# A change to a kernel

A Trainium2 kernel in raw Bass. Each change is traced through the code before it is run; then its result is given, and at the end why.

## The inputs

From the reference program:

~~~python
D_MODEL = 1024
BATCH = 1
SEQ = 256
DEPTH = 1
D_MIX = D_MODEL
ATTN_HEADS = 8
ATTN_HD = 64
ATTN_W = ATTN_HEADS * ATTN_HD
MOBA_BLOCK = 256
MOBA_TOPK = 3
Q_BLOCK = 128
REC_HEADS = 4
REC_DK = 128
REC_DV = 128
REC_W = REC_HEADS * REC_DK
REC_VW = REC_HEADS * REC_DV
REC_CHUNK = 64
PEER_HEADS = 8
PEER_NKEYS = 128
PEER_N = PEER_NKEYS * PEER_NKEYS
PEER_DKEY = 256
PEER_TOPK = 16
PEER_TOKEN_BLOCK = 128
NORM_EPS = 1e-6
IN_WIDTHS = [ATTN_W, ATTN_W, ATTN_W, REC_W, REC_W, REC_VW, REC_VW]
IN_COLS = sum(IN_WIDTHS)
IN_SPLITS = [int(c) for c in np.cumsum(IN_WIDTHS)[:-1]]
DEPTH_2 = 2
CHUNK = 64
HEAD_DIM = 64
CONV_WIDTH = D_MODEL // 2
LRU_WIDTH = D_MODEL // 2
CONV_GROUPS = CONV_WIDTH // HEAD_DIM
LRU_HEADS = LRU_WIDTH // HEAD_DIM
SHORT_CONV_K = 3
LRU_CONV_K = 4
RG_C = 8.0
SB_HEADS = D_MODEL // HEAD_DIM
D_FF = ((8 * D_MODEL // 3 + 255) // 256) * 256
N_MOD = 6
EPS = 1e-6
_drawn_inputs = setup_inputs
def setup_inputs(seed=0):
    out = dict(first_inputs(seed))
    for name, value in second_inputs(seed + 1).items():
        if name != "x":
            out[name + "_2"] = value
    return out
def setup_inputs(seed=0):
    import zlib
    import numpy as np
    out = dict(_drawn_inputs(seed))
    spreads = {}
    factors = {'norm2_g': 4.53,
     'l0_mix_norm_2': 5.714,
     'l0_conv_b_b_2': 64.0,
     'l0_rg_a_b_2': 200.0,
     'l0_rg_x_b_2': 200.0,
     'l0_ffn_norm_2': 43.364,
     'l1_mix_norm_2': 200.0,
     'l1_q_norm_2': 200.0,
     'l1_k_norm_2': 200.0,
     'l1_ffn_norm_2': 53.483}
    for name, (base, spread) in spreads.items():
        noise = np.random.default_rng([zlib.crc32(name.encode()), seed]).standard_normal(out[name].shape)
        drawn = base * np.exp(spread * noise) if base else spread * noise
        out[name] = __import__('jax').numpy.asarray(drawn.astype(out[name].dtype))
    for name, factor in factors.items():
        out[name] = (out[name] * factor).astype(out[name].dtype)
    return out
~~~

## The kernel

This version passes the check below. Parts that the changes do not touch are left out, as marked.

~~~python
from contextlib import ExitStack
import numpy as np
import concourse.bass as bass
from concourse import mybir
F32 = mybir.dt.float32
F32R = mybir.dt.float32r
I32 = mybir.dt.int32
U32 = mybir.dt.uint32
ALU = mybir.AluOpType
ACT = mybir.ActivationFunctionType
AX = mybir.AxisListType
P = 128
D = 1024
T = 256
KT = D // P
# ... lines 16 to 19 left out
SLOTS = PH * TOPK
FF = 2816
FU = FF // P
# ... lines 23 to 25 left out
NEG = -1e30
LAYERS = [("inproj", 14), ("outproj", 4), ("peerq", 8), ("l0in", 10), ("l0out", 4),
          ("ffn0", FU), ("qkv", 12), ("l1out", 4), ("ffn1", FU)]
UNIT0, UNITS = {}, {}
_at = 0
for _name, _n in LAYERS:
    UNIT0[_name], UNITS[_name] = _at, _n
# ... lines 33 to 36 left out
ADA_OPS = 64
# ... lines 38 to 55 left out
MCOL_AT = [5 * 512, 6 * 512, 5 * 512]
# ... lines 57 to 68 left out
def build(nc, xT, cols_d, w_d, alibi_d, masks_d, ident_d, tri_d, blk_d, sbmask_d, iota_d, subk_d, rg_d,
          u_d, v_d, out):
    with ExitStack() as ctx:
        def sb(name, shape, dt=F32):
            return ctx.enter_context(nc.sbuf_tensor(name, shape, dt))
# ... lines 74 to 76 left out
        bank = [psum[:, 512 * i:512 * i + 512] for i in range(8)]
# ... lines 78 to 81 left out
        NORM = bank[7]
# ... lines 83 to 86 left out
        hT = sb("hT", [P, KT, T])
        sq = sb("sq", [P, KT, T])
        rstd = sb("rstd", [P, T])
        lnv = sb("lnv", [P, T])
# ... lines 91 to 93 left out
        mcol = sb("mcol", [P, 96])
        gain = sb("gain", [P, 4, 8])
        silc = sb("silc", [P, 8])
        small = sb("small", [P, 64])
        S = {}
# ... lines 99 to 101 left out
        arena = first.enter_context(nc.sbuf_tensor("arena", [P, ARENA], F32))
        def place(base, items, on=arena):
            at, arena = base, on
            for name, shape, *dt in items:
                n = int(np.prod(shape))
                v = arena[:, at:at + n]
                if dt:
                    v = v.bitcast(dt[0])
                if len(shape) == 2:
                    v = v.rearrange("p (a b) -> p a b", b=shape[1])
                elif len(shape) == 3:
                    v = v.rearrange("p (a b c) -> p a b c", b=shape[1], c=shape[2])
                S[name] = v
                at += n
            assert at <= on.shape[1], (at, items[0][0])
            return at
# ... lines 118 to 133 left out
        sq_flat = sq[:, :, :].rearrange("p a b -> p (a b)")
# ... lines 135 to 145 left out
        xh = sb("xh", [P, KT, T])
        second = sb("second", [P, 12544])
        for n, shape in [(f"{n}{i}", [P, 256]) for i in (0, 1) for n in ("fh", "fl")] + \
                        [("yh", [P, KT, T]), ("yl", [P, KT, T])] + \
                        [(f"{n}{i}", [P, 1024]) for i in (0, 1) for n in ("dhi", "dlo")] + [("xl", [P, KT, T])] + \
                        [(f"{n}{i}", [P, 2048]) for i in (0, 1) for n in ("whi", "wlo")]:
# ... lines 152 to 168 stand in the diff
            return ap.bitcast(F32R)
        def col(name, i=0, n=1):
            return cols[:, COL[name][0] + i:COL[name][0] + i + n]
        x_in = sem("x_in")
# ... lines 173 to 176 left out
        unit_done = sem("unit_done")
# ... lines 178 to 181 left out
        norm_sq, norm_sum, norm_rs, norm_out = (sem(n) for n in (
            "norm_sq", "norm_sum", "norm_rs", "norm_out"))
        h_new = sem("h_new")
# ... lines 185 to 198 left out
        silc_ready, ada_mac, mcol_ps, mcol_ready, lam_a, lam_b = (sem(n) for n in (
            "silc_ready", "ada_mac", "mcol_ps", "mcol_ready", "lam_a", "lam_b"))
        ada_in = [sem(f"ada_in{i}") for i in range(ADA_RING)]
        ada_in_late = [sem(f"ada_in_late{i}") for i in range((ADA_OPS - ADA_LATE) // 2)]
# ... lines 203 to 207 left out
        w_hi, w_lo, d_hi, d_lo, x_hi, x_lo, f_full, f_hi, f_lo = (sem(n) for n in (
# ... lines 209 to 213 left out
        class Order:
            def __init__(self, eng, s):
                self.eng, self.s, self.n = eng, s, 0
            def mark(self, ins):
                ins.then_inc(self.s, 1)
                self.n += 1
                return self.n
            def wait(self, n=None):
                self.eng.wait_ge(self.s, self.n if n is None else n)
        H_MIX, H_F, H_L0, H_FFN0, H_L1, H_FINAL = 4, 20, 28, 36, 44, 52
        def wait_unit_out(eng, g, it=0):
            for name, base, per in (("outproj", 0, 1), ("l0out", H_F, 2), ("l1out", H_FFN0, 2)):
                if UNIT0[name] <= g < UNIT0[name] + UNITS[name]:
                    eng.wait_ge(h_new, base + per * (g - UNIT0[name] + 1))
                    return
            for f in (0, 1):
                j = g - UNIT0[f"ffn{f}"]
                if 0 <= j < FU:
                    eng.wait_ge(f_full, it * 4 + (FU * f + j + 1))
# ... lines 233 to 263 left out
        def _(sp):
# ... lines 265 to 267 left out
            def load_ada(upto):
                for i in range(ada_next[0], min(upto, ADA_OPS)):
                    if i == 3:
                        sp.wait_ge(norm_sum, 1)
# ... lines 272 to 279 left out
            def wait_slot(g, it=0):
# ... lines 281 to 283 left out
                if b >= SPLIT0:
                    for f, k in (("ffn0", 0), ("ffn1", 1)):
                        if UNIT0[f] <= b < UNIT0[f] + FU:
                            sp.wait_ge(d_lo, it * 4 + (b - UNIT0[f] + 1 + FU * k))
# ... lines 288 to 292 left out
                sp.wait_ge(unit_done, it * 4 + (b + 1))
            sp.dma_start(cols[:, :], cols_d).then_inc(x_in, 16)
            sp.dma_start(hT[:, :, :], xT).then_inc(x_in, 16)
# ... lines 296 to 305 left out
            sp.wait_ge(unit_done, SPLIT0)
            sp.wait_ge(mcol_ps, 16)
# ... lines 308 to 317 left out
            sp.wait_ge(h_new, H_FINAL)
            sp.dma_start(out, hT[:, :, :]).then_inc(stored, 16)
            sp.wait_ge(stored, 16)
        @block.gpsimd
        def _(pool):
# ... lines 323 to 330 left out
            seq.wait()
            pool.wait_ge(hg_f, 4)
            g.tensor_scalar(flat(S["kk"]), flat(S["fT"]), -1.0, 1.0, ALU.mult, ALU.add).then_inc(hg_kk, 1)
# ... lines 334 to 348 left out
            pool.wait_ge(h_new, H_MIX)
# ... lines 350 to 374 left out
            for i in range(ADA_OPS):
                if i >= ADA2_RING:
                    pool.wait_ge(ada_mac, ADA_OPS + i - ADA2_RING + 1)
# ... lines 378 to 384 stand in the diff
            pool.wait_ge(late_in, 64)
            for h in range(SBH):
                pool.wait_ge(z_w, h + 1)
# ... lines 388 to 390 left out
        @block.scalar
        def _(act):
            a = nc.scalar
# ... lines 394 to 419 stand in the diff
                    act.wait_ge(unit_done, it * 4 + (g - 1))
                a.activation(r32(S[f"whi{g % 2}"]), slot(g, 0, 2048), ACT.Copy).then_inc(w_hi, 1)
            def split_down(f, j, it=0):
                g = UNIT0[f"ffn{f}"] + j
                if j >= 2:
                    act.wait_ge(ffn_used, it * 4 + down_done(f, j - 2))
                a.activation(r32(S[f"dhi{j % 2}"]), slot(g, 2048, 3072), ACT.Copy).then_inc(d_hi, 1)
            def read_unit(g, fn, dst, **kw):
                act.wait_ge(unit_done, g + 1)
# ... lines 429 to 432 left out
            a.activation(silc[:, :], col("c", 0, 8), ACT.Silu).then_inc(silc_ready, 1)
# ... lines 434 to 438 left out
            a.activation(small[:, 8:12], small[:, 4:8], ACT.Sigmoid).then_inc(lam_b, 1)
            load_log_exp()
            act.wait_ge(hg_f, 4)
            a.activation(flat(S["lf"]), flat(S["fT"]), ACT.Ln).then_inc(hg_lf, 1)
            def level_exp(i):
                act.wait_ge(hg_d, 2 * i + 2)
                a.activation(flat(S[f"D{i % 2}"]), flat(S[f"D{i % 2}"]), ACT.Exp).then_inc(hg_e, 1)
# ... lines 446 to 476 left out
            for tt in range(TT):
# ... lines 478 to 480 left out
                a.activation(flat(S["osq"]), bank[2 + tt][:, :], ACT.Square).then_inc(rec_ss, 1)
            act.wait_ge(rec_var, 2)
            seq.mark(a.activation(S["osm"][:, 40:48], S["osm"][:, 32:40], ACT.Ln, scale=1.0 / P, bias=col("eps")))
            seq.wait()
            a.activation(S["osm"][:, 48:56], S["osm"][:, 40:48], ACT.Exp, scale=-0.5).then_inc(rec_rs, 1)
            for tt in range(TT):
                act.wait_ge(rec_t, tt + 1)
                for h in range(RH):
                    a.activation(S["cat"][:, 4 + h, tt * P:(tt + 1) * P], bank[4 + tt][:, h * P:(h + 1) * P],
                                 ACT.Copy, scale=col("recg", h)).then_inc(rec_cat, 1)
# ... lines 491 to 506 left out
            seq.wait()
            a.activation(small[:, 28:32], small[:, 24:28], ACT.Ln, bias=col("one")).then_inc(lam_b, 1)
            def gate_exp(gp):
# ... lines 510 to 512 left out
                a.activation(g3, g3, ACT.Exp).then_inc(gate_e, 1)
# ... lines 514 to 517 left out
            def diag(c, n):
# ... lines 519 to 521 left out
                a.activation(S["diag"][:, c % DIAGS, :], ident[:, :], ACT.Copy,
                             scale=S["wts"][:, n // SLOTS, n % SLOTS:n % SLOTS + 1]).then_inc(diag_ready, 1)
# ... lines 524 to 526 left out
            def tail_square(tt):
                for half in range(2):
                    act.wait_ge(t_add, 2 * tt + half + 1)
                    a.activation(sq[:, 4 * half:4 * half + 4, own(tt)], hT[:, 4 * half:4 * half + 4, own(tt)],
                                 ACT.Square).then_inc(t_sq, 1)
            def tail_first(tt):
                act.wait_ge(t_sum, tt + 1)
                seq.mark(a.activation(lnv[:, own(tt)], TAIL[:, own(tt)], ACT.Ln, scale=1.0 / D, bias=col("eps")))
                seq.wait()
                a.activation(lnv[:, own(1 - tt)], lnv[:, own(tt)], ACT.Exp, scale=-1.0).then_inc(t_rr, 1)
                a.activation(rstd[:, own(tt)], lnv[:, own(tt)], ACT.Exp, scale=-0.5).then_inc(t_rr, 1)
            def tail_second(tt):
# ... lines 539 to 541 left out
                seq.wait()
                a.activation(lnv[:, own(1 - tt)], lnv[:, own(tt)], ACT.Exp, scale=-0.5).then_inc(t_r2, 1)
            def tail_high(tt):
                for k in range(KT):
                    act.wait_ge(t_y, 8 * tt + k + 1)
                    if tt == 0 and k == 0:
                        act.wait_ge(unit_done, SPLIT0)
                        act.wait_ge(hn_t, 4)
                    a.activation(r32(xh[:, k, own(tt)]), sq[:, k, own(tt)], ACT.Identity, bias=mcol[:, k:k + 1]
                                 ).then_inc(x_hi, 1)
            gate_exp(0)
            gelu(0)
            for c, n in enumerate(V_PE):
# ... lines 555 to 567 left out
                if n in (190, 196):
                    if n == 190:
                        act.wait_ge(idx_ready, len(BATCH))
                        act.wait_ge(mcol_ps, 16)
# ... lines 572 to 582 left out
            for j in range(2):
                act.wait_ge(unit_done, G0 + j + 1)
# ... lines 585 to 595 left out
            for b in range(8):
                act.wait_ge(rg_ps, b // 2 + 1)
                dst = S["rT"] if b < 4 else S["iT"]
                a.activation(dst[:, b % 4, :], bank[2 + b // 2][:, 256 * (b % 2):256 * (b % 2) + 256], ACT.Sigmoid,
                             bias=col("ba" if b < 4 else "bx", b % 4)).then_inc(rg_sig, 1)
# ... lines 601 to 611 left out
            a.activation(flat(S["l1"]), flat(S["tT"]), ACT.Ln, scale=2.0).then_inc(lru_l, 1)
            a.activation(flat(S["l2"]), flat(S["tT"]), ACT.Ln, bias=col("one")).then_inc(lru_l, 1)
            split(G0 + 9)
            act.wait_ge(lru_d, 1)
            a.activation(flat(S["l1"]), flat(S["l1"]), ACT.Exp, scale=0.5).then_inc(lru_s, 1)
            split(G0 + 10)
            act.wait_ge(cat0_full, 1)
            a.activation(r32(flat(S["cat0h"][:, 4:8, :])), flat(S["hs"]), ACT.Copy).then_inc(cat0_hi, 1)
            wait_unit_out(act, G0 + 8)
# ... lines 621 to 631 stand in the diff
                def hidden(j, u, it):
                    act.wait_ge(unit_done, it * 4 + (G0 + u + 1))
                    if not isinstance(j, int) or j >= 2:
                        act.wait_ge(f_full, it * 4 + (n0 + u - 1))
                    a.activation(S[f"sg{u % 2}"], bank[(G0 + u) % 2][:, 0:256], ACT.Silu).then_inc(ffn_silu, 1)
                    act.wait_ge(f_full, it * 4 + (n0 + u + 1))
                    if not isinstance(j, int) or j >= 2:
                        act.wait_ge(ffn_used, it * 4 + down_done(f, u - 2))
                    a.activation(r32(S[f"fh{u % 2}"]), S[f"fa{u % 2}"], ACT.Copy).then_inc(f_hi, 1)
                def body(j, u, it):
                    hidden(j, u, it)
                    split(G0 + u + 2, it)
                    split_down(f, u + 2, it)
                body(0, 0, 0)
                body(1, 1, 0)
                looped(act, 2, FU - 4, body)
                for j in range(FU - 4, FU):
                    hidden(j, j, 0)
                    if j < FU - 2:
                        split(G0 + j + 2)
                        split_down(f, j + 2)
# ... lines 653 to 659 stand in the diff
                a.activation(S["rsh"][:, i, :], bank[2 + i % 2][:, :], ACT.Ln, scale=1.0 / HD, bias=col("eps")
                             ).then_inc(qk_ln, 1)
            for i in range(8):
                dst = flat((S["qT"] if i < 4 else S["kT"])[:, 2 * (i % 4):2 * (i % 4) + 2, :])
                read_unit(G0 + i, ACT.Copy, dst)
                split(G0 + i + 2)
# ... lines 666 to 668 left out
                a.activation(S["sqh"][:, i % 2, :], dst, ACT.Square).then_inc(qk_sq, 1)
# ... lines 670 to 672 left out
            for c in range(4):
                read_unit(G0 + 8 + c, ACT.Copy, S["vrow"][:, :, 256 * c:256 * c + 256])
                split(G0 + 10 + c)
                for i in (2 * c, 2 * c + 1):
                    act.wait_ge(qk_ln, i + 1)
                    a.activation(S["rsh"][:, i, :], S["rsh"][:, i, :], ACT.Exp, scale=-0.5).then_inc(qk_rs, 1)
            def z_first(h):
# ... lines 680 to 682 left out
                seq.wait()
                seq.mark(a.activation(S[f"ez{b}"], S[f"az{b}"], ACT.Exp, scale=-1.0))
                seq.wait()
                if h >= 2:
                    act.wait_ge(z_sp, h - 1)
                a.activation(S[f"lz{b}"], S[f"ez{b}"], ACT.Ln, bias=col("one")).then_inc(z_ln, 1)
            def z_second(h):
# ... lines 690 to 692 left out
                a.activation(S[f"wz{h % 2}"], S[f"ls{h % 2}"], ACT.Exp).then_inc(z_w, 1)
            def z_copy(pr):
                act.wait_ge(z_o, 2 * pr + 2)
                a.activation(r32(S["oTh"][:, pr, :]), bank[6 + pr % 2][:, 0:256], ACT.Copy).then_inc(z_out, 1)
            for h in range(SBH + 3):
                if h < SBH:
                    z_first(h)
                if 0 <= h - 1 < SBH:
# ... lines 701 to 711 stand in the diff
            v = nc.vector
            seq = Order(dve, dve_seq)
            def norm(n, gains, dst):
                dve.wait_ge(norm_rs, n + 1)
                for k in range(KT):
                    v.scalar_tensor_tensor(dst[:, k, :], hT[:, k, :], gains[:, k:k + 1], rstd[:, :],
# ... lines 718 to 728 stand in the diff
                                ALU.subtract).then_inc(w_lo, 1)
            def split_down(f, j, it=0):
                g, n = UNIT0[f"ffn{f}"] + j, FU * f + j
                dve.wait_ge(d_hi, it * 4 + (n + 1))
                v.tensor_tensor(r32(S[f"dlo{j % 2}"]), slot(g, 2048, 3072), S[f"dhi{j % 2}"],
                                ALU.subtract).then_inc(d_lo, 1)
            ada_next = [0]
            def ada_ops(upto):
                for i in range(ada_next[0], upto):
                    layer, j = i // ADA_OPS, i % ADA_OPS
                    k = j % 8
                    if layer:
                        w, acc = ada2_slot[j % ADA2_RING], ada2_acc[j // 8]
                        dve.wait_ge(ada2_in[j % ADA2_RING], 16 * (j // ADA2_RING + 1))
                    else:
                        (w, landed_ada, count), acc = ada_slot(j), ada_acc[j // 8]
                        dve.wait_ge(landed_ada, count)
                    if i == 0:
                        dve.wait_ge(silc_ready, 1)
                    if k == 0:
                        v.tensor_scalar(acc, w, silc[:, k:k + 1], None, ALU.mult).then_inc(ada_mac, 1)
                    else:
                        dve.wait_ge(ada_mac, i)
                        v.scalar_tensor_tensor(acc, w, silc[:, k:k + 1], acc, ALU.mult, ALU.add).then_inc(ada_mac, 1)
                ada_next[0] = max(ada_next[0], upto)
            def modulation(ps, lo, hi):
                seq.mark(v.tensor_tensor(mcol[:, lo:hi], psum[:, ps:ps + hi - lo], col("adab", lo, hi - lo), ALU.add))
                seq.wait()
                for i, (n, c) in enumerate((("mix0", 8), ("ffng0", 32), ("mix1", 56), ("ffng1", 80))):
                    if lo <= c < hi:
                        seq.mark(v.scalar_tensor_tensor(gain[:, i, :], mcol[:, c:c + 8], 1.0, col(n, 0, 8),
                                                        ALU.add, ALU.mult))
                seq.wait()
            def read_unit(g, dst):
                dve.wait_ge(unit_done, g + 1)
                v.tensor_copy(dst, bank[g % 2][:, :]).then_inc(unit_out[g % 2], 1)
            dve.wait_ge(x_in, 48)
            v.tensor_tensor(small[:, 4:8], col("lb", 0, 4), col("lb", 4, 4), ALU.subtract).then_inc(lam_a, 1)
            v.tensor_scalar(small[:, 16:20], col("lam", 0, 4), -1.0, None, ALU.mult).then_inc(dve_seq, 1)
            seq.n += 1
            seq.wait()
            v.tensor_tensor(small[:, 20:24], small[:, 16:20], col("lam", 0, 4), ALU.max).then_inc(lam_a, 1)
# ... lines 771 to 774 left out
            seq.wait()
            wait_unit_out(dve, 2)
            wait_unit_out(dve, 3)
            for h in range(RH):
                v.tensor_scalar(S["fT"][:, h, :], S["fT"][:, h, :], small[:, 12 + h:13 + h], small[:, 8 + h:9 + h],
                                ALU.mult, ALU.add).then_inc(hg_f, 1)
            seq.mark(v.memset(flat(S["D1"]), 1.0))
            seq.wait()
# ... lines 783 to 788 left out
            def level_diff(i):
# ... lines 790 to 795 left out
                v.tensor_tensor(Dd[:, :, 0, :], ref, cum[:, :, 0, :], ALU.subtract).then_inc(hg_d, 1)
                v.tensor_tensor(Dd[:, :, 1, :], cum[:, :, 1, :], ref, ALU.subtract).then_inc(hg_d, 1)
# ... lines 798 to 809 left out
            def at_logits(i):
# ... lines 811 to 814 left out
                v.tensor_tensor(S[f"L{b}"], bank[4][:, :], S["alibi"][:, i, :], ALU.add).then_inc(at_l, 1)
# ... lines 816 to 821 left out
                seq.wait()
                v.tensor_scalar(m, m, -1.0, None, ALU.mult).then_inc(at_mx, 1)
            def at_norm(i):
# ... lines 825 to 830 left out
                seq.wait()
# ... lines 832 to 834 left out
            def at_store(i):
                dve.wait_ge(at_o, i + 1)
                p0 = 64 * (i % 2)
                if i < 4:
                    c = 2 * (i // 2)
                    v.tensor_copy(S["cat"][p0:p0 + 64, c:c + 2, P:T],
                                  bank[6][p0:p0 + 64, 0:T].rearrange("p (a t) -> p a t", a=2)).then_inc(at_cat, 1)
# ... lines 842 to 846 left out
            for u in range(4, 14):
                if u in (6, 7):
                    read_unit(u, flat(S["ka"][:, 2 * (u - 6):2 * (u - 6) + 2, :]))
                if u in (8, 9, 10, 11):
                    c = u % 2
                    dst = S["va"] if u < 10 else S["irow"]
                    dve.wait_ge(unit_done, u + 1)
# ... lines 854 to 1045 left out
            for n in range(ROWS):
# ... lines 1047 to 1059 left out
                if n == 40:
# ... lines 1061 to 1063 left out
                    seq.wait()
# ... lines 1065 to 1067 left out
                if n == 55:
                    dve.wait_ge(mcol_ps, 16)
                    modulation(MCOL_AT[0], 0, 48)
                    seq.mark(v.tensor_tensor(gg, col("normf", 0, 8), gain[:, 0, :], ALU.mult))
                    v.tensor_tensor(gf2, col("normf", 0, 8), col("normf", 0, 8), ALU.mult).then_inc(mcol_ready, 1)
                    dve.wait_ge(mcol_ready, 1)
# ... lines 1074 to 1105 left out
            for k in range(4):
# ... lines 1107 to 1117 left out
                if k < 3:
                    seq.wait()
                if k in (0, 2):
                    split(G0 + 4 + k // 2)
            def product(j):
                dve.wait_ge(unit_done, G0 + j + 1)
# ... lines 1124 to 1128 left out
            def conv(k):
                if k:
                    seq.wait()
# ... lines 1132 to 1139 left out
            def conv_gate(j):
                dve.wait_ge(unit_done, G0 + j + 1)
# ... lines 1142 to 1144 left out
            def low(half, src, n):
                dve.wait_ge(cat0_hi, n)
                v.tensor_tensor(r32(flat(S["cat0l"][:, 4 * half:4 * half + 4, :])), flat(src),
                                flat(S["cat0h"][:, 4 * half:4 * half + 4, :]), ALU.subtract).then_inc(cat0_ready, 1)
# ... lines 1149 to 1158 left out
            v.tensor_tensor(flat(S["l1"]), flat(S["l1"]), flat(S["l2"]), ALU.subtract).then_inc(lru_d, 1)
# ... lines 1160 to 1165 left out
            for b in range(LH):
                v.tensor_tensor_scan(S["hs"][:, b, :], S["aT"][:, b, :], S["bT"][:, b, :], 0.0,
                                     ALU.mult, ALU.add).then_inc(lru_s, 1)
# ... lines 1169 to 1174 left out
            seq.wait()
            conv_gate(8)
            conv_gate(9)
            low(0, S["cv"], 2)
# ... lines 1179 to 1193 stand in the diff
                    fa, fh, fl = (S[f"{n}{u % 2}"] for n in ("fa", "fh", "fl"))
                    dve.wait_ge(ffn_silu, it * 4 + (FU * f + u + 1))
                    if not isinstance(j, int) or j >= 2:
                        dve.wait_ge(f_lo, it * 4 + (FU * f + u - 1))
                    v.tensor_tensor(fa, S[f"sg{u % 2}"], bank[(G0 + u) % 2][:, 256:512], ALU.mult
                                    ).then_inc(f_full, 1)
                    dve.wait_ge(f_hi, it * 4 + (FU * f + u + 1))
# ... lines 1201 to 1207 stand in the diff
                    split(G0 + u + 2, it)
                    ada_late(3 * u + 2)
                    split_down(f, u + 2, it)
                    ada_late(3 * u + 3)
                body(0, 0, 0)
                body(1, 1, 0)
                if f == 0:
                    for j in range(2, FU - 4):
                        body(j, j, 0)
                else:
                    looped(dve, 2, FU - 4, body)
                for j in range(FU - 4, FU):
                    hidden(j, j, 0)
                    ada_late(3 * j + 3)
# ... lines 1222 to 1229 stand in the diff
                                           mcol[:, m0 + k:m0 + k + 1], hT[:, k, :], ALU.mult, ALU.add
                                           ).then_inc(h_new, 1)
# ... lines 1232 to 1246 stand in the diff
                dst = flat((S["qT"] if i < 4 else S["kT"])[:, 2 * (i % 4):2 * (i % 4) + 2, :])
                dve.wait_ge(qk_rs, i + 1)
                v.scalar_tensor_tensor(dst, dst, small[:, 44:45] if i < 4 else col("kn"), S["rsh"][:, i, :],
# ... lines 1250 to 1255 stand in the diff
                z = bank[2 + b][:, 0:384]
                dve.wait_ge(z_ln, h + 1)
                v.scalar_tensor_tensor(S[f"sp{b}"], z, 0.0, S[f"lz{b}"], ALU.max, ALU.add).then_inc(z_sp, 1)
                dve.wait_ge(z_sp, h + 1)
# ... lines 1260 to 1263 left out
                v.scalar_tensor_tensor(S[f"ls{b}"], z, 1.0, S[f"sp{b}"], ALU.mult, ALU.subtract).then_inc(z_ls, 1)
            def z_second(h):
# ... lines 1266 to 1268 left out
                v.tensor_tensor(S[f"ls{b}"], S[f"ls{b}"], bank[4 + b][:, 0:384], ALU.add).then_inc(z_arg, 1)
            def z_low(pr):
                dve.wait_ge(z_out, pr + 1)
                v.tensor_tensor(r32(S["oTl"][:, pr, :]), bank[6 + pr % 2][:, 0:256], S["oTh"][:, pr, :],
                                ALU.subtract).then_inc(z_lo, 1)
# ... lines 1274 to 1277 left out
                    z_first(h)
                if h >= 4 and h % 2 == 0 and (h - 4) // 2 < 8:
                    z_low((h - 4) // 2)
# ... lines 1281 to 1295 stand in the diff
                    wait_unit_out(pe, g - 2, it)
            def features(g, src, ready=None):
                w = slot(g, 0, 2048).rearrange("p (b k c) -> p b k c", b=2, k=KT)
                for b in range(2):
                    for k in range(KT):
                        if ready is not None and b == 0:
                            pe.wait_ge(ready[0], ready[1] + k + 1)
                        ins = t.matmul(bank[g % 2][:, b * T:(b + 1) * T], w[:, b, k, :], src[:, k, :],
                                       start=(k == 0), stop=(k == KT - 1))
                ins.then_inc(unit_done, 1)
            def rows(g, src):
                w = slot(g, 0, 2048).rearrange("p (b k c) -> p b k c", b=2, k=KT)
                for tt in range(TT):
                    for k in range(KT):
                        ins = t.matmul(bank[g % 2][:, tt * 256:tt * 256 + 256].rearrange("p (b c) -> p b c", b=2),
                                       src[:, k, tt * P:(tt + 1) * P], w[:, :, k, :],
                                       start=(k == 0), stop=(k == KT - 1))
                ins.then_inc(unit_done, 1)
            THREE = ((0, 0), (0, 1), (1, 0))
            def split_features(g, hi, lo, ready=None):
# ... lines 1316 to 1329 stand in the diff
                wait_unit_out(pe, g - 2)
                w = [S[f"{n}{g % 2}"].rearrange("p (b k c) -> p b k c", b=2, k=KT) for n in ("whi", "wlo")]
                for tt in range(TT):
                    for k in range(KT):
                        for i, j in THREE:
                            ins = t.matmul(bank[g % 2][:, tt * 256:tt * 256 + 256].rearrange("p (b c) -> p b c", b=2),
                                           r32((hi, lo)[j][:, k, tt * P:(tt + 1) * P]), r32(w[i][:, :, k, :]),
                                           start=(k == 0 and i + j == 0), stop=(k == KT - 1 and i == 1))
                ins.then_inc(unit_done, 1)
# ... lines 1339 to 1450 left out
            def scores(b):
                tt, h, n = BATCH[b]
                wait_unit_out(pe, UNIT0["peerq"] + h + n - 1)
# ... lines 1454 to 1461 left out
            def columns(layer, lo, hi, ps):
                for m in range(lo, hi):
                    pe.wait_ge(ada_mac, ADA_OPS * layer + 8 * (m // 2) + 8)
                    acc = (ada2_acc if layer else ada_acc)[m // 2]
                    for c in range(3):
                        at = ADA_COLS * (m % 2) + c * P
                        o = ps + 3 * (m - lo) + c
                        ins = t.matmul(psum[:, o:o + 1], acc[:, at:at + P], ones[:, 0:1], start=True, stop=True)
                    ins.then_inc(mcol_ps, 1)
# ... lines 1471 to 1484 left out
            def v_row(c, n):
# ... lines 1486 to 1488 left out
                if n == 0:
                    wait_unit_out(pe, UNIT0["peerq"] + 6)
                    wait_unit_out(pe, UNIT0["peerq"] + 7)
                if n == SLOTS:
                    pe.wait_ge(sc_in, 9)
                    pe.wait_ge(mcol_ready, 1)
# ... lines 1495 to 1544 left out
            w = [S[f"{n}{g % 2}"].rearrange("p (b k c) -> p b k c", b=2, k=KT) for n in ("whi", "wlo")]
            for half in (1, 0):
                pe.wait_ge(cat0_ready, 2 - half)
                for b in range(2):
                    for k in range(4 * half, 4 * half + 4):
                        for i, jj in THREE:
                            ins = t.matmul(bank[g % 2][:, b * T:(b + 1) * T], r32(w[i][:, b, k, :]),
                                           r32(S[("cat0h", "cat0l")[jj]][:, k, :]),
                                           start=(b == 0 and k == 4 and i + jj == 0),
# ... lines 1554 to 1561 stand in the diff
                    g = G0 + u
                    pe.wait_ge(w_lo, it * 4 + (g - SPLIT0 + 1))
                    if isinstance(j, int) and j < 2:
                        wait_unit_out(pe, g - 2)
# ... lines 1566 to 1579 stand in the diff
                    pe.wait_ge(f_lo, it * 4 + (FU * f + u + 1))
                    w = [S[f"{n}{u % 2}"].rearrange("p (n c) -> p n c", n=KT) for n in ("dhi", "dlo")]
                    first = isinstance(j, int) and j == 0
                    last = isinstance(j, int) and j == FU - 1
                    for n in range(KT):
                        for i, jj in THREE:
                            ins = t.matmul(bank[2 + n // 2][:, 256 * (n % 2):256 * (n % 2) + 256],
                                           r32(w[i][:, n, :]), r32(S[f"{('fh', 'fl')[jj]}{u % 2}"]),
                                           start=(first and n % 2 == 0 and i + jj == 0), stop=(last and i == 1),
                                           skip_group_check=True)
# ... lines 1590 to 1592 left out
                        ins.then_inc(ffn_used, 1)
                def both(j, u, it):
                    gate_up(j, u, it)
                    down(j - 1, u - 1, it)
# ... lines 1597 to 1607 stand in the diff
                if i >= 2:
                    pe.wait_ge(qk_ln, i - 1)
                t.matmul(bank[2 + i % 2][:, :], S["blk"], S["sqh"][:, i % 2, :], start=True, stop=True
                         ).then_inc(qk_sum, 1)
            for j in range(12):
                if j < 8:
                    split_features(G0 + j, xh, xl, 24 if j == 0 else None)
                else:
                    split_rows(G0 + j, xh, xl)
                if j == 0:
# ... lines 1618 to 1623 stand in the diff
            def z_scores(h):
                if h == 0:
                    pe.wait_ge(qk_ready, 8)
                if h >= 2:
                    pe.wait_ge(z_ls, h - 1)
                p0, pr = 64 * (h % 2), h // 2
                q, k = S["qT"][p0:p0 + 64, pr, :], S["kT"][p0:p0 + 64, pr, :]
                o = bank[2 + h % 2]
                t.matmul(o[:, 0:T], k[:, 0:P], q, start=True, stop=True)
                t.matmul(o[:, T:T + P], k[:, P:T], q[:, P:T], start=True, stop=True).then_inc(z_ps, 1)
            def z_after(h):
                pe.wait_ge(z_lk, h + 1)
                if h == 1:
                    pe.wait_ge(mcol_ready, 2)
# ... lines 1638 to 1644 left out
            def z_value(h):
# ... lines 1646 to 1651 left out
                t.matmul(o[:, 0:T], S["vrow"][:, 0, h * HD:(h + 1) * HD], w[:, 0:T], start=True, stop=False,
                         skip_group_check=True)
                t.matmul(o[:, P:T], S["vrow"][:, 1, h * HD:(h + 1) * HD], w[:, T:T + P], start=False, stop=True,
                         skip_group_check=True).then_inc(z_o, 1)
            for h in range(SBH + 2):
                if h < SBH:
                    z_scores(h)
                if 0 <= h - 1 < SBH:
                    z_after(h - 1)
                if 0 <= h - 2 < SBH:
# ... lines 1662 to 1669 stand in the diff
    return w.reshape(8, 128, n, 2, 128).transpose(2, 1, 3, 0, 4).reshape(n, 128, 2048)
def ffn_tiles(gate, up, down):
    n = gate.shape[1] // 128
    g, u = (w.reshape(8, 128, n, 128).transpose(2, 1, 0, 3).reshape(n, 128, 1024) for w in (gate, up))
# ... lines 1674 to 1683 left out
    w["l0out"] = tiles(I["l0_w_out_2"])
    w["ffn0"] = ffn_tiles(*(I[f"l0_ffn_w_{n}_2"] for n in ("gate", "up", "down")))
    w["qkv"] = tiles(I["l1_w_qkv_2"])
    w["l1out"] = tiles(I["l1_w_out_2"])
    w["ffn1"] = ffn_tiles(*(I[f"l1_ffn_w_{n}_2"] for n in ("gate", "up", "down")))
# ... lines 1689 to 1711 left out
def constants():
    q, k = np.arange(256)[:, None], np.arange(256)[None, :]
    alibi = np.zeros((128, 6, 512), np.float32)
    for i in range(6):
        for c in range(2 if i < 4 else 4):
            slope = np.float32(2.0 ** (-8.0 * (at_head(i, c) + 1) / HEADS))
            bias = np.where(k <= q, -slope * (q - k).astype(np.float32), np.float32(NEG)).astype(np.float32)
# ... lines 1719 to 1724 left out
    before = (s < t).astype(np.float32)
# ... lines 1726 to 1745 left out
~~~

## The check

Each version is built for the chip and then run in the instruction-level simulator with its race detector on. The run must end, and the outputs must be finite and agree with the reference within bounds. A version can fail by a data race, a semaphore race, a deadlock, NaN or inf, wrong values, a read of memory that it has not written, or a refusal by the build. The simulator fills memory that was never written with NaN and refuses most reads of bytes that still belong to an earlier tile. The race detector takes semaphore waits and drains, with what follows from them, as order. Queue order serves between TensorE's matmuls and transposes, except in the row-tile case below; on another engine it does not order a compute instruction's write after an earlier compute instruction's read, whatever the distance. It also counts as data races, when nothing orders them, two engines on one PSUM bank and 32-partition quadrant, reads included; two matmuls from different row tiles of one tiling mode into one bank and quadrant; and two Pool instructions in which different Q7 cores both read or both write the same 16 partitions, the cores being counted from each operand's start partition. A wait on an engine's compute instruction covers its earlier compute instructions. Most reads of SBUF or PSUM bytes last written under another tensor's name are refused, padding included.

## Change 1, to the kernel above

~~~diff
--- before.py
+++ after.py
@@ -152,17 +152,19 @@
             tensor = sb(n, shape)
             S[n] = tensor[:, :, :] if len(shape) == 3 else tensor[:, :]
         xl = S["xl"]
+        S["sqh"] = sb("sqh", [P, 2, 512])[:, :, :]
         place(0, [("rxp", (4, 259)), ("gg", (4, 256)), ("ac", (4, 256)), ("prod", (4, 258)), ("xr", (4, 256)),
                   ("cv", (4, 256)), ("rT", (4, 256)), ("iT", (4, 256)), ("aT", (4, 256)), ("tT", (4, 256)),
                   ("l1", (4, 256)), ("rgw", (8, 128))], second)
         S["ix"], S["l2"], S["bT"], S["hs"] = S["iT"], S["rT"], S["l1"], S["tT"]
         place(0, [(f"{n}{i}", (256,)) for i in (0, 1) for n in ("sg", "fa")], second)
-        place(0, [("qT", (8, 256)), ("kT", (8, 256)), ("vrow", (2, 1024))] +
+        place(0, [("qT", (8, 256)), ("kT", (8, 256)), ("spare", (2048,))] +
                  [(f"{n}{i}", (384,)) for n in ("az", "ez", "lz", "sp", "lk", "ls", "wz") for i in (0, 1)] +
                  [("tri", (128,)), ("blk", (128,)), ("sbmask", (2, 384))], second)
         ada2_slot = [second[:, 7168 + ADA_STEP * i:7168 + ADA_STEP * (i + 1)] for i in range(ADA2_RING)]
         ada2_acc = [second[:, 1024 + ADA_STEP * i:1024 + ADA_STEP * (i + 1)] for i in range(8)]
-        place(6144, [("rsh", (8, 512)), ("sqh", (2, 512))], second)
+        place(7168, [("rsh", (8, 512))], second)
+        S["vrow"] = sq_flat.rearrange("p (a b) -> p a b", b=1024)
         S["cat0h"] = S["oTh"] = S["yh"]
         S["cat0l"] = S["oTl"] = S["yl"]
         def r32(ap):
@@ -378,7 +380,6 @@
                 g.dma_start(ada2_slot[i % ADA2_RING].rearrange("p (u c) -> p u c", u=2), ada_weights(1, i)
                             ).then_inc(ada2_in[i % ADA2_RING], 16)
             pool.wait_ge(h_new, H_FFN0)
-            pool.wait_ge(mcol_ps, 32)
             g.dma_start(S["tri"], tri_d).then_inc(late_in, 16)
             g.dma_start(S["blk"], blk_d).then_inc(late_in, 16)
             g.dma_start(S["sbmask"], sbmask_d).then_inc(late_in, 16)
@@ -394,26 +395,30 @@
             seq = Order(act, act_seq)
             def load_log_exp():
                 a.preload_act_table_set("natural_log_exp_and_others")
-            def norm(n, need_h, xn_free=None, shift=None):
+            def squares(n, ks, need_h=None):
+                for k in ks:
+                    if need_h is not None:
+                        act.wait_ge(h_new, need_h - KT + k + 1)
+                    a.activation(sq[:, k, :], hT[:, k, :], ACT.Square).then_inc(norm_sq, 1)
+            def rsqrt(n):
+                act.wait_ge(norm_sum, n + 1)
+                seq.mark(a.activation(lnv[:, :], NORM[:, 0:T], ACT.Ln, scale=1.0 / D, bias=col("eps")))
+                seq.wait()
+                a.activation(rstd[:, :], lnv[:, :], ACT.Exp, scale=-0.5).then_inc(norm_rs, 1)
+            def norm(n, need_h):
                 if n:
                     load_log_exp()
-                if need_h and shift is None:
+                if need_h:
                     act.wait_ge(h_new, need_h)
+                squares(n, range(KT))
+                rsqrt(n)
+            def high(n, shift, xn_free):
                 for k in range(KT):
-                    if shift is not None:
-                        act.wait_ge(h_new, need_h - KT + k + 1)
-                    a.activation(sq[:, k, :], hT[:, k, :], ACT.Square).then_inc(norm_sq, 1)
-                act.wait_ge(norm_sum, n + 1)
-                seq.mark(a.activation(lnv[:, :], NORM[:, 0:T], ACT.Ln, scale=1.0 / D, bias=col("eps")))
-                seq.wait()
-                a.activation(rstd[:, :], lnv[:, :], ACT.Exp, scale=-0.5).then_inc(norm_rs, 1)
-                if shift is not None:
-                    for k in range(KT):
-                        act.wait_ge(norm_out, 8 * n + k + 1)
-                        if k == 0:
-                            act.wait_ge(unit_done, xn_free)
-                        a.activation(r32(xh[:, k, :]), sq[:, k, :], ACT.Identity, bias=shift[:, k:k + 1]
-                                     ).then_inc(x_hi, 1)
+                    act.wait_ge(norm_out, 8 * n + k + 1)
+                    if k == 0:
+                        act.wait_ge(unit_done, xn_free)
+                    a.activation(r32(xh[:, k, :]), sq[:, k, :], ACT.Identity, bias=shift[:, k:k + 1]
+                                 ).then_inc(x_hi, 1)
             def split(g, it=0):
                 act.wait_ge(landed[g % RING], it * 16 + 16 * (g // RING + 1))
                 if g >= SPLIT0 + 2:
@@ -621,11 +626,19 @@
             wait_unit_out(act, G0 + 9)
             a.activation(r32(flat(S["cat0h"][:, 0:4, :])), flat(S["cv"]), ACT.Copy).then_inc(cat0_hi, 1)
             split(G0 + 11)
-            for j in range(4):
-                split(UNIT0["l0out"] + 2 + j)
-                if j >= 2:
-                    split_down(0, j - 2)
-            norm(2, H_L0, UNIT0["ffn0"], shift=mcol[:, 24:32])
+            def into_ffn(f, n, need_h, shift):
+                G0 = UNIT0[f"ffn{f}"]
+                for j in range(3):
+                    split(G0 - 2 + j)
+                    if j == 2:
+                        split_down(f, 0)
+                    squares(n, (2 * j, 2 * j + 1), need_h)
+                squares(n, (6, 7), need_h)
+                rsqrt(n)
+                high(n, shift, G0)
+                split(G0 + 1)
+                split_down(f, 1)
+            into_ffn(0, 2, H_L0, mcol[:, 24:32])
             def silu(f):
                 G0 = UNIT0[f"ffn{f}"]
                 n0 = FU * f
@@ -653,7 +666,10 @@
                     elif f == 0:
                         split(G0 + j + 2)
             silu(0)
-            norm(3, H_FFN0, UNIT0["qkv"], shift=mcol[:, 48:56])
+            load_log_exp()
+            squares(3, range(KT), H_FFN0)
+            rsqrt(3)
+            high(3, mcol[:, 48:56], UNIT0["qkv"])
             G0 = UNIT0["qkv"]
             def qk_log(i):
                 act.wait_ge(qk_sum, i + 1)
@@ -701,11 +717,7 @@
                     z_second(h - 1)
                 if h >= 3 and h % 2 == 1 and (h - 3) // 2 < 8:
                     z_copy((h - 3) // 2)
-            for j in range(4):
-                split(UNIT0["l1out"] + 2 + j)
-                if j >= 2:
-                    split_down(1, j - 2)
-            norm(4, H_L1, UNIT0["ffn1"], shift=mcol[:, 72:80])
+            into_ffn(1, 4, H_L1, mcol[:, 72:80])
             silu(1)
         @block.vector
         def _(dve):
@@ -718,11 +730,15 @@
                                            ALU.mult, ALU.mult).then_inc(norm_out, 1)
             def norm_split(n, gains, shift):
                 dve.wait_ge(norm_sum, n + 1)
-                norm(n, gains, sq)
-                for k in range(KT):
-                    dve.wait_ge(x_hi, 8 * n + k + 1)
-                    v.scalar_tensor_tensor(r32(xl[:, k, :]), sq[:, k, :], shift[:, k:k + 1], xh[:, k, :],
-                                           ALU.add, ALU.subtract).then_inc(x_lo, 1)
+                dve.wait_ge(norm_rs, n + 1)
+                for k in range(KT + 1):
+                    if k < KT:
+                        v.scalar_tensor_tensor(sq[:, k, :], hT[:, k, :], gains[:, k:k + 1], rstd[:, :],
+                                               ALU.mult, ALU.mult).then_inc(norm_out, 1)
+                    if k:
+                        dve.wait_ge(x_hi, 8 * n + k)
+                        v.scalar_tensor_tensor(r32(xl[:, k - 1, :]), sq[:, k - 1, :], shift[:, k - 1:k],
+                                               xh[:, k - 1, :], ALU.add, ALU.subtract).then_inc(x_lo, 1)
             def split(g, it=0):
                 dve.wait_ge(w_hi, it * 4 + (g - SPLIT0 + 1))
                 v.tensor_tensor(r32(S[f"wlo{g % 2}"]), slot(g, 0, 2048), S[f"whi{g % 2}"],
@@ -1179,15 +1195,16 @@
             split(G0 + 11)
             def gated_residual(name, m0, f):
                 for j in range(4):
-                    split(UNIT0[name] + j + 2)
-                    if j >= 2:
-                        split_down(f, j - 2)
                     g = UNIT0[name] + j
                     dve.wait_ge(unit_done, g + 1)
                     for k in (2 * j, 2 * j + 1):
                         ins = v.scalar_tensor_tensor(hT[:, k, :], bank[g % 2][:, 256 * (k % 2):256 * (k % 2) + 256],
                                                      mcol[:, m0 + k:m0 + k + 1], hT[:, k, :], ALU.mult, ALU.add)
                         ins.then_inc(h_new, 1)
+                    if j < 3:
+                        split(g + 2)
+                    if j == 2:
+                        split_down(f, 0)
             def swiglu(f, m0):
                 G0 = UNIT0[f"ffn{f}"]
                 def hidden(j, u, it):
@@ -1201,7 +1218,7 @@
                     v.tensor_tensor(r32(fl), fa, fh, ALU.subtract).then_inc(f_lo, 1)
                 def ada_late(n):
                     if f == 0:
-                        ada_ops(min(ADA_OPS + n, 2 * ADA_OPS))
+                        ada_ops(min(ADA_OPS + n + 1, 2 * ADA_OPS))
                 def body(j, u, it):
                     hidden(j, u, it)
                     ada_late(3 * u + 1)
@@ -1222,8 +1239,11 @@
                     if j < FU - 2:
                         split(G0 + j + 2)
                         split_down(f, j + 2)
-                    elif f == 0:
+                    elif f == 0 and j == FU - 2:
                         split(G0 + j + 2)
+                if f == 0:
+                    dve.wait_ge(mcol_ps, 22)
+                    modulation(MCOL_AT[1], 48, 66)
                 for k in range(KT):
                     dve.wait_ge(bank_full, 4 * f + k // 2 + 1)
                     v.scalar_tensor_tensor(hT[:, k, :], bank[2 + k // 2][:, 256 * (k % 2):256 * (k % 2) + 256],
@@ -1232,15 +1252,13 @@
             gated_residual("l0out", 16, 0)
             dve.wait_ge(h_new, H_L0)
             norm_split(2, gain[:, 1, :], mcol[:, 24:32])
+            split(UNIT0["ffn0"] + 1)
+            split_down(0, 1)
             swiglu(0, 40)
             dve.wait_ge(h_new, H_FFN0)
-            dve.wait_ge(mcol_ps, 22)
-            modulation(MCOL_AT[1], 48, 66)
+            G0 = UNIT0["qkv"]
+            split(G0 + 1)
             norm_split(3, gain[:, 2, :], mcol[:, 48:56])
-            dve.wait_ge(mcol_ps, 32)
-            modulation(MCOL_AT[2], 66, 96)
-            v.tensor_copy(small[:, 46:47], col("one")).then_inc(mcol_ready, 1)
-            G0 = UNIT0["qkv"]
             for i in range(10):
                 split(G0 + 2 + i)
             for i in range(8):
@@ -1250,6 +1268,9 @@
                                        ALU.mult, ALU.mult).then_inc(qk_ready, 1)
             split(G0 + 12)
             split(G0 + 13)
+            dve.wait_ge(mcol_ps, 32)
+            modulation(MCOL_AT[2], 66, 96)
+            v.tensor_copy(small[:, 46:47], col("one")).then_inc(mcol_ready, 1)
             dve.wait_ge(late_in, 64)
             def z_first(h):
                 b = h % 2
@@ -1281,15 +1302,20 @@
             gated_residual("l1out", 64, 1)
             dve.wait_ge(h_new, H_L1)
             norm_split(4, gain[:, 3, :], mcol[:, 72:80])
+            split(UNIT0["ffn1"] + 1)
+            split_down(1, 1)
             swiglu(1, 88)
         @block.tensor
         def _(pe):
             t = nc.tensor
-            def norm(n):
-                for k in range(KT):
+            def sums(n, ks):
+                for k in ks:
                     pe.wait_ge(norm_sq, 8 * n + k + 1)
                     ins = t.matmul(NORM[:, 0:T], ones[:, :], sq[:, k, :], start=(k == 0), stop=(k == KT - 1))
-                ins.then_inc(norm_sum, 1)
+                    if k == KT - 1:
+                        ins.then_inc(norm_sum, 1)
+            def norm(n):
+                sums(n, range(KT))
             def unit_start(g, it=0, regs=False):
                 pe.wait_ge(landed[g % RING], it * 16 + 16 * (g // RING + 1))
                 if g >= 2:
@@ -1316,14 +1342,15 @@
                 pe.wait_ge(w_lo, g - SPLIT0 + 1)
                 wait_unit_out(pe, g - 2)
                 w = [S[f"{n}{g % 2}"].rearrange("p (b k c) -> p b k c", b=2, k=KT) for n in ("whi", "wlo")]
-                for b in range(2):
-                    for k in range(KT):
-                        if ready is not None and b == 0:
-                            pe.wait_ge(x_lo, ready + k + 1)
-                        for i, j in THREE:
-                            ins = t.matmul(bank[g % 2][:, b * T:(b + 1) * T], r32(w[i][:, b, k, :]),
-                                           r32((hi, lo)[j][:, k, :]), start=(k == 0 and i + j == 0),
-                                           stop=(k == KT - 1 and i == 1))
+                order = [(b, k) for b in range(2) for k in range(KT)] if ready is None else \
+                        [(b, k) for k in range(KT) for b in range(2)]
+                for b, k in order:
+                    if ready is not None and b == 0:
+                        pe.wait_ge(x_lo, ready + k + 1)
+                    for i, j in THREE:
+                        ins = t.matmul(bank[g % 2][:, b * T:(b + 1) * T], r32(w[i][:, b, k, :]),
+                                       r32((hi, lo)[j][:, k, :]), start=(b == 0 and k == 0 and i + j == 0),
+                                       stop=(k == KT - 1 and i == 1), skip_group_check=True)
                 ins.then_inc(unit_done, 1)
             def split_rows(g, hi, lo):
                 pe.wait_ge(w_lo, g - SPLIT0 + 1)
@@ -1554,8 +1581,10 @@
                                            stop=(k == 3 and i == 1), skip_group_check=True)
             ins.then_inc(unit_done, 1)
             for j in range(1, 4):
+                if j == 3:
+                    sums(2, range(0, 4))
                 split_features(g + j, S["cat0h"], S["cat0l"])
-            norm(2)
+            sums(2, range(4, KT))
             def swiglu(f):
                 G0 = UNIT0[f"ffn{f}"]
                 def gate_up(j, u, it):
@@ -1566,14 +1595,16 @@
                     else:
                         pe.wait_ge(f_full, it * 4 + (FU * f + u - 1))
                     w = [S[f"{n}{g % 2}"].rearrange("p (b k c) -> p b k c", b=2, k=KT) for n in ("whi", "wlo")]
-                    for b in range(2):
-                        for k in range(KT):
-                            if isinstance(j, int) and j == 0 and b == 0:
-                                pe.wait_ge(x_lo, 16 * (1 + f) + k + 1)
-                            for i, jj in THREE:
-                                ins = t.matmul(bank[g % 2][:, b * T:(b + 1) * T], r32(w[i][:, b, k, :]),
-                                               r32((xh, xl)[jj][:, k, :]), start=(k == 0 and i + jj == 0),
-                                               stop=(k == KT - 1 and i == 1))
+                    paced = isinstance(j, int) and j == 0
+                    order = [(b, k) for k in range(KT) for b in range(2)] if paced else \
+                            [(b, k) for b in range(2) for k in range(KT)]
+                    for b, k in order:
+                        if paced and b == 0:
+                            pe.wait_ge(x_lo, 16 * (1 + f) + k + 1)
+                        for i, jj in THREE:
+                            ins = t.matmul(bank[g % 2][:, b * T:(b + 1) * T], r32(w[i][:, b, k, :]),
+                                           r32((xh, xl)[jj][:, k, :]), start=(b == 0 and k == 0 and i + jj == 0),
+                                           stop=(k == KT - 1 and i == 1), skip_group_check=True)
                     ins.then_inc(unit_done, 1)
                 def down(j, u, it):
                     pe.wait_ge(d_lo, it * 4 + (FU * f + u + 1))
@@ -1597,11 +1628,12 @@
                 gate_up(0, 0, 0)
                 both(1, 1, 0)
                 looped(pe, 2, FU, both)
+                if f == 0:
+                    columns(1, 0, 6, MCOL_AT[1])
                 down(FU - 1, FU - 1, 0)
             swiglu(0)
-            columns(1, 0, 6, MCOL_AT[1])
             norm(3)
-            columns(1, 6, 16, MCOL_AT[2])
+            columns(1, 6, 8, MCOL_AT[2])
             G0 = UNIT0["qkv"]
             def qk_sums(i):
                 pe.wait_ge(qk_sq, i + 1)
@@ -1618,6 +1650,7 @@
                     pe.wait_ge(late_in, 64)
                 if 1 <= j <= 8:
                     qk_sums(j - 1)
+            columns(1, 8, 16, MCOL_AT[2] + 6)
             pe.wait_ge(qk_ln, 8)
             wait_unit_out(pe, G0 + 10)
             wait_unit_out(pe, G0 + 11)
@@ -1662,8 +1695,10 @@
                     z_value(h - 2)
             pe.wait_ge(z_lo, 8)
             for j in range(4):
+                if j == 3:
+                    sums(4, range(0, 4))
                 split_features(UNIT0["l1out"] + j, S["oTh"], S["oTl"])
-            norm(4)
+            sums(4, range(4, KT))
             swiglu(1)
 def tiles(w):
     n = w.shape[1] // 256
~~~

### Trace

1. The diff, in order.
- Tensors: `sqh` becomes its own [P,2,512] tensor; `vrow` moves from `second` 4096..6144 onto `sq`; `rsh` moves from 6144 to 7168; `spare` fills the gap.
- Pool: `mcol_ps` 32 wait removed before three late DMAs.
- ACT: `norm` is split into `squares`, `rsqrt`, `high`; `into_ffn` interleaves splits and squares; norm 3 is inlined.
- DVE: `norm_split` staggered; `gated_residual` reordered; `ada_late` one op ahead; both late `modulation` calls moved; splits of ffn0/ffn1 unit 1 and qkv unit 1 moved.
- PE: `sums` in two halves; k-major order and one `start` per bank; `columns(1, ...)` cut into 0..6, 6..8, 8..16 and moved.

2. Layout. `second`: qT 0..2048, kT 2048..4096, spare 4096..6144, fourteen 384s to 11520, tri, blk, sbmask to 12544, exactly its width. The accumulators start at 1024; with the old layout joining at 7168, eight take 768 each: acc3 ends at 4096, acc4..7 cover 4096..7168. `rsh` covers 7168..11264.

3. Does anything overwrite acc4..7 before `columns(1, 8, 16)`, now after all twelve qkv units? ACT writes qT/kT, 0..4096; acc3 is consumed by `columns(1, 6, 8)` before unit 0 on PE, and ACT waits `unit_done`. `rsh` starts where acc7 ends. az0 at 6144 belongs to the z phase, whose scores follow the columns on PE and wait `qk_ready` 8. The DVE z writes follow `z_ln`. The live accumulators remain untouched.

4. `rsh` over the ada slots: DVE finishes op 127 at u=20, since 3*20+3+1=64. It does so before the last `h_new`, and ACT waited for H_FFN0 in `squares(3, ...)`. Its DMA writes were covered by `ada2_in`. The late DMAs at 11520..12544 have the same cover from `pool.wait_ge(h_new, H_FFN0)`; the removed wait guarded only acc and old layout, which those DMAs do not touch.

5. `vrow` in `sq`, 2048 floats, fits. Writer: ACT on units 8..11. Earlier readers: PE norm 3, ACT `high`, DVE low halves; qkv unit 0 waits `x_lo` 25..32, so `unit_done` covers them all. Reader: PE `z_value`, after `wait_unit_out` for units 10 and 11, which covers the earlier ACT copies. Next writer: ACT `squares(4, (0,1))` waits `h_new` 37, produced by DVE after l1out unit 0, behind every z matmul on PE. Matmuls complete in program order by the Trainium skill's TensorE page. No overlap is left.

6. `sqh` is written by ACT Square before `qk_sums` reads it; same name, so no foreign bytes. It adds 4 KiB per partition. The ring and several tensors have left-out sizes, so an exact total cannot be formed; the printed tensors show no overflow.

7. `into_ffn(0, 2, ...)`, F = ffn0's first unit. ACT: split F-2, squares 0,1; split F-1, squares 2,3; split F, down 0, squares 4,5; squares 6,7. DVE: residual F-4, split F-2; residual F-3, split F-1; residual F-2, split F, down 0; residual F-1. Could PE stall in `sums(2, range(0, 4))` before unit F-1? It needs `norm_sq` 17..20; square 3 needs `h_new` 24, DVE's residual of unit F-3, already issued by PE. ACT split F-1 needs unit F-3 done. Nothing needs unit F-1. The later half needs `h_new` 28, after F-1. The same counts hold for f=1 with `h_new` 37..44. The w and d counts still include unit 1 and down 1 once on each engine. No cycle appears.

8. The sum stays open in bank 7 while unit F-1 uses bank 0 or 1. For norm 4, bank 7 was a z output bank; `pe.wait_ge(z_lo, 8)` puts ACT's copies and DVE's low reads before the first start. Closed.

9. `norm_split`: k=0 writes sq0, `norm_out` 8n+1; k=1 writes sq1, then waits `x_hi` 8n+1, uses sq0, shift 0:1, xh0; k=8 handles column 7 with `x_hi` 8n+8. Of DVE, ACT `high` needs only `norm_out` 8n+k+1, posted before DVE's wait. The RAW on sq goes through `norm_out`, ACT and `x_hi`. PE's reads of sq end before `norm_sum`. ACT's k=0 `unit_done` wait protects xh, and xl through `x_hi`.

10. PSUM starts: the first matmul of b=0 clears bits across the whole bank; b=1's first matmul has start false and finds clear bits, hence overwrites. The Trainium skill's PSUM page gives this as a legal idiom for disjoint columns, 0..256 and 256..512. In k-major order, `x_lo` is waited at b=0 before both halves of each k. `(1,0)` ends both groups with stop at k=7. Values are unchanged.

11. Does `columns(1, 0, 6)` before `down(21)` hang? It needs `ada_mac` 64+24=88, reached mid-FFN by DVE. Outputs go to bank 6; `down` uses 2..5. DVE waits 22 after hidden(21), whose unit precedes the columns on PE. Then modulation 48..66 writes mcol needed for norm 3, not the 40..47 being read.

12. `columns(1, 6, 8)` writes bank 5 columns 0..5 after norm 3, so after residual reads through `h_new` 36. `columns(1, 8, 16)` begins at +6 and writes to +29: thirty columns, `mcol_ps` 32. DVE waits 32 after its qkv splits; PE needs nothing later from DVE to get there. Bank 5 is next written in `z_after(1)`, after `mcol_ready` 2. mcol 66..71 is ready before the l1out residual.

13. DVE qkv unit 0's split stays in the loop at j=20; unit 1's follows H_FFN0, while ACT did both. `w_lo` order stays 0, 1, 2. PE reaches unit 1 only after unit 0, so no cycle.

14. The removed table preloads: the phases before `into_ffn` end with Ln/Exp and Copy, so Ln/Exp are the functions last used; after `silu(0)` the preload remains. Lines around the l0 preload are left out, but this affects load placement rather than values.

15. Forecast: no fault followed. The riskiest access is the z-value matrix in `sq`, closed by `x_lo` before its write and `h_new` 37 before its overwrite; the remaining uncertainty is the unseen SBUF total.

Verdict before the run: it passes the check (chance of passing: 87 in 100).

### Result

The version passed the check. It also gave the right result on a Trainium2 chip.

## Why change 1 passed

A near version deadlocked:

~~~text
DeadlockException: Deadlock detected!
simulate(): machine quiescent with 18 timeline(s) still parked — deadlock:
  core 0 I-10385: parked on SemWait { wait: SyncWait { sync_type: semaphore, id: 103, ant_name: Some("late_in"), wait_mode: sem_ge_imm, wait_value: Some(64), wait_reg: None }, receive_overhead_ns: 12 }
  core 0 I-11904: parked on SemWait { wait: SyncWait { sync_type: semaphore, id: 227, ant_name: Some("w_lo"), wait_mode: sem_ge_reg, wait_value: None, wait_reg: Some("SP_tmp_349") }, receive_overhead_ns: 0 }
[cut]
~~~

From that version to this one:

~~~diff
--- before.py
+++ after.py
@@ -381,5 +381,4 @@
                             ).then_inc(ada2_in[i % ADA2_RING], 16)
             pool.wait_ge(h_new, H_FFN0)
-            pool.wait_ge(mcol_ps, 32)
             g.dma_start(S["tri"], tri_d).then_inc(late_in, 16)
             g.dma_start(S["blk"], blk_d).then_inc(late_in, 16)
~~~

The fragile place is the order of `columns(1, 8, 16)`, `late_in` and Pool's late DMAs. After `swiglu(0)` and `columns(1, 6, 8)`, `mcol_ps` stands at 16 + 6 + 2 = 24. PE then runs qkv unit 0 and reaches `pe.wait_ge(late_in, 64)` under `if j == 0`. The last eight increments come only from `columns(1, 8, 16)`, placed after the twelve units.

In the near version Pool waits for `mcol_ps` 32 before it issues the `tri`, `blk` and `sbmask` DMAs. PE waits for Pool and Pool waits for PE. The message shows I-10385 parked on `late_in` at 64, likely PE's wait, since the engine is not named. The parked `w_lo` wait is likely a consequence. The code and the message decide the case: Pool's wait must not depend on an increment that PE issues only behind its own wait for Pool's DMAs.

Without Pool's wait, `pool.wait_ge(h_new, H_FFN0)` suffices. The late tensors lie at 11520..12544 of `second`, clear of the accumulators at 1024..7168. The old ada weight slots, 7168..11008, are clear of them too, and all 128 ada operations precede that residual in DVE's code. The original kernel kept the Pool wait safely, because `columns(1, 6, 16)` stood before the qkv loop.

The trace in hindsight. No step showed the deciding cycle. Step 4 came nearest: it established that `pool.wait_ge(h_new, H_FFN0)` covers the late DMAs, so the wait could go, but never why it had to. Step 12 moved `columns(1, 8, 16)` and tested its order against DVE, not against PE's `late_in` wait on Pool.

Step 4 is false in "the removed wait guarded only acc and old layout". `vrow` and `spare` are both 2048 floats, so the late tensors sat at 11520..12544 before too, and the accumulators end at 7168: it guarded neither.

Steps 6 and 14 rested partly on left-out lines; the pass settles the space doubt, and the correct output on the chip supports the table placement.

To carry over. When work that increments a semaphore is moved later on one engine, list every wait for its final count on other engines, and check that the moving engine does not first wait for what those engines issue behind that wait.
